# State-space branch, latent attention and MLP over two token sequences

A Trainium2 kernel in Tile, and a series of changes to it. Each change is traced through the code, then its result is given.

The kernel splits the fp32 operands given to `mm3` into a high and a low `F32R` part, and `mm3` adds three TensorE matmuls in PSUM. `ssm` runs 32 groups through sorted timed events: `prep` builds matrices for each pair of groups on GpSimd and TensorE, and `group` rotates, scans and multiplies one group. `latents` and `qkv` project the tokens and store keys, values and queries; a `Later` queue delays the evacuations of their matmuls from PSUM by a counted number of steps. Tile tracks reads and writes and gives each tag its pool's slots, so a tile's first write waits until the slot's earlier holder has been read for the last time. `ssm` yields `"manual"` before its event loop, and `MANUAL` lists PE, Activation, DVE, Pool and SP, so those queues follow the order in which the code writes the instructions.

## The kernel

This version passes the check below. Parts that the changes do not touch are left out, as marked.

~~~python
from contextlib import ExitStack
import numpy as np
import concourse.bass as bass
import concourse.tile as tile
from concourse import mybir
F32 = mybir.dt.float32
F32R = mybir.dt.float32r
AF = mybir.ActivationFunctionType
ALU = mybir.AluOpType
AX = mybir.AxisListType
PSUM = bass.MemoryType.PSUM
D = 1024
TP, TS = 512, 2048
T = TP + TS
NB = T // 512
H = 8
G = 32
EPS = 1e-6
SCALE = 1.0 / float(np.sqrt(96.0))
NJ = 322
FF = 4096
NG = 2
ENG = mybir.EngineType
ATT_COST = 1.2
PRE_COST = 1.28
WAIT = 7
DVE_SUM = (2, 4)
POOL_X = ()
GLU_AT = 20
GLU_LAG = 0.0
QB = 1
SPARE = True
PT = 2
MX = 3
HB = 10
SSM_COST = 6.5
V_AT = 6
UR = 3
QR = 2
E_STT = False
N2, N3 = 10, 6
K_AT = 2
S0, S1 = 5, 30
PREP_AT = 11.0
GLU_COST = 2.6
R_COST = 5.2
Q_COST = 1.0
FX, FU, FM = True, True, True
X_POOL = False
QK_COST = 0.87
ES = 16
EW = [w for w in (8, 16, 32, 64, 128, 256) if w >= ES]
SLOT = 0.5
SSM_P = 9.8
QKV = [("k", 0), ("q", 4), ("v", 0), ("q", 5), ("k", 1), ("v", 1), ("q", 0), ("k", 2), ("v", 2), ("q", 1),
       ("k", 3), ("v", 3), ("q", 2), ("q", 3)]
UH = 10
QO = 2
QP = 3
CX = 4
CB = 1
A1_COST = 5.2
DEC_SB = True
SPY = 1
MANUAL = (ENG.PE, ENG.Activation, ENG.DVE, ENG.Pool, ENG.SP)
def order(n):
    return np.arange(n).reshape(n // 8, 8).T.reshape(-1)
def result(gen):
    while True:
        try:
            next(gen)
        except StopIteration as e:
            return e.value
def paced(state):
    while state:
        s = min(state, key=lambda s: s[:2])
        try:
            r = next(s[2])
        except StopIteration:
            state.remove(s)
            continue
        s[0] += r
        yield r
class Later:
    def __init__(self):
        self.due = []
    def __bool__(self):
        return bool(self.due)
    def add(self, n, f):
        while len(self.due) < n:
            self.due.append([])
        self.due[n - 1].append(f)
    def step(self):
        for f in self.due.pop(0) if self.due else ():
            f()
class Weights:
    DMA, HI, LO = 6, 4, 3
    def __init__(self, build, pool, raw_pool, srcs):
        self.build, self.pool, self.raw_pool, self.srcs = build, pool, raw_pool, srcs
        self.raw, self.tiles = {}, {}
        self.n = [0, 0, 0]
        self.clock = self.used = 0
    def load(self, upto):
        while self.n[0] < min(upto, len(self.srcs)):
            raw = self.raw_pool.tile([128, 4, 128], F32, tag="wr", name="wr")
            self.build.dma(raw, self.srcs[self.n[0]][0])
            self.raw[self.n[0]] = raw
            self.n[0] += 1
    def cast(self, upto):
        while self.n[1] < min(upto, len(self.srcs)):
            i = self.n[1]
            self.load(i + 1)
            wh = self.pool.tile([128, 4, 128], F32R, tag="wh", name="wh")
            wl = self.pool.tile([128, 4, 128], F32R, tag="wl", name="wl")
            self.build.hi(wh, self.raw[i])
            self.tiles[i] = (wh, wl)
            self.n[1] += 1
    def rest(self, upto):
        while self.n[2] < min(upto, len(self.srcs)):
            i = self.n[2]
            self.cast(i + 1)
            wh, wl = self.tiles[i]
            self.build.lo(wl, self.raw.pop(i), wh, self.srcs[i][1])
            self.n[2] += 1
    def tick(self):
        c = self.clock
        if c % 1 == 0:
            self.rest(int(c) + self.LO)
        else:
            self.cast(int(c) + self.HI)
            self.load(int(c) + self.DMA)
        self.clock += 0.5
    def take(self):
        self.rest(self.used + 1)
        self.used += 1
        return self.tiles.pop(self.used - 1)
class Build:
    def __init__(self, tc, ins, outs):
        self.tc, self.nc, self.i, self.o = tc, tc.nc, ins, outs
        self.spare = None
    def dma(self, out, in_):
        self.nc.sync.dma_start(out=out, in_=in_)
    def hi(self, out, in_, **kw):
        self.nc.scalar.activation(out, in_, AF.Copy, **kw)
    def lo(self, out, in_, hi, eng=None):
        (eng or self.nc.vector).tensor_tensor(out, in_, hi.bitcast(F32), ALU.subtract)
    def mm3(self, ps, wh, wl, xh, xl, start=True, stop=True):
        mm = self.nc.tensor.matmul
        mm(ps, wh, xh, start=start, stop=False)
        mm(ps, wh, xl, start=False, stop=False)
        mm(ps, wl, xh, start=False, stop=stop)
    def pool(self, es, side, name, bufs, psum=False):
        kw = {"space": PSUM} if psum else {}
        return es.enter_context(self.tc.tile_pool(name=name, bufs=bufs, side=side, **kw))
    def constants(self, pool):
        nc = self.nc
        self.ones = pool.tile([128, 128], F32, name="ones")
        nc.vector.memset(self.ones, 1.0)
        self.ident = pool.tile([128, 128], F32, name="ident")
        self.dma(self.ident, self.i["ident"])
        self.mhalf = pool.tile([128, 1], F32, name="mhalf")
        nc.vector.memset(self.mhalf, -0.5)
        self.gains = pool.tile([128, 36], F32, name="gains")
# ... lines 164 to 168 left out
    def rstd(self, sq, dim, ps_pool, sp, ptag, keep=None, by=None):
        nc = self.nc
        n = sq.shape[-1] // 128
        st = ps_pool.tile([128, n], F32, tag=ptag, name="stat")
        for j in range(n):
            nc.tensor.matmul(st[:, j:j + 1], sq[:, 128 * j:128 * j + 128], self.ones[:, 0:1], start=True, stop=True)
        c = sp.tile([128, n], F32, tag="stcol", name="stcol") if keep is None else keep
# ... lines 176 to 187 left out
        r = ps_pool.tile([128, 128 * n], F32, tag=ptag, name="rstd")
# ... lines 189 to 192 left out
    def load_w(self, pool, raw_pool, name, nk, cols, step, gains=None, between=None):
        wh = pool.tile([128, nk, cols], F32R, name=name + "h")
        wl = pool.tile([128, nk, cols], F32R, name=name + "l")
        for k in range(0, nk, step):
            raw = raw_pool.tile([128, step, cols], F32, tag="wraw", name="wraw")
# ... lines 198 to 210 left out
    def ssum(self, x, n, sp, tag):
        nc = self.nc
        w = x.shape[-1]
        sq = sp.tile([128, n, w], F32, tag=tag, name=tag)
        for k in range(n):
            nc.scalar.activation(sq[:, k], x[:, k], AF.Square)
        m = n
        while m > 1:
            m //= 2
            nc.gpsimd.tensor_tensor(sq[:, 0:m], sq[:, 0:m], sq[:, m:2 * m], ALU.add)
        return sq[:, 0]
    def project_u(self, es):
        nc = self.nc
        S = "right"
# ... lines 225 to 233 left out
        def split_x(k):
            h_ = xp.tile([128, 512], F32R, tag="xh", name="xh")
            l_ = xp.tile([128, 512], F32R, tag="xl", name="xl")
            self.hi(h_, x[:, k])
            self.lo(l_, x[:, k], h_)
            xh.append(h_)
            xl.append(l_)
        def first_x(k):
            self.dma(x[:, k], self.i["xT"][:, k, 0:512])
            split_x(k)
        x = xr.tile([128, 8, 512], F32, tag="x", name="x")
        wh, wl = self.load_w(wp, rp, "w_u", 8, 512, 1, self.g1, first_x)
        yield 0.0
        for b in range(NB):
            if b:
                x = xr.tile([128, 8, 512], F32, tag="x", name="x")
# ... lines 250 to 254 left out
            acc = sp.tile([128, 512], F32, tag="acc", name="acc", bufs=2)
            add = nc.vector if b in DVE_SUM else nc.gpsimd
            for k in range(8):
                sq = acc if k == 0 else sp.tile([128, 512], F32, tag="sq", name="sq", bufs=4)
# ... lines 259 to 262 left out
            rs = sp.tile([128, 512], F32, tag="rs", name="rs", bufs=2)
            nc.scalar.activation(rs, r, AF.Copy)
            self.dma(self.rs1[b:b + 1], rs[0:1])
            for ms in ((0, 1), (2, 3)):
                todo = [(m, pm.tile([128, 512], F32, tag="mm", name="mm")) for m in ms]
# ... lines 268 to 271 left out
                for m, ps in todo:
                    o = op.tile([128, 512], F32, tag="o", name="o")
# ... lines 274 to 276 left out
    def store_u(self, m, t0, o):
        n = o.shape[1]
        if t0 < TP:
            d, j = self.uT[m][:, t0 // 64:(t0 + n) // 64, 0:64], 64
        else:
            d, j = self.uT[m][:, (t0 - TP) // 256:(t0 - TP + n) // 256, 64:320], 256
        self.dma(d, o.rearrange("p (t j) -> p t j", j=j))
    def project_qkv(self, es):
        nc = self.nc
        S = "right"
# ... lines 287 to 291 left out
        with ExitStack() as es_c:
# ... lines 293 to 299 left out
            def load_x(n):
                if n < 2 * NB:
                    xs[n] = []
                    for k in range(0, 8, 2):
                        x = xr.tile([128, 2, 256], F32, tag="x", name="x")
                        self.dma(x, self.i["xT"][:, k:k + 2, 256 * n:256 * n + 256])
                        xs[n] += [x[:, 0], x[:, 1]]
            def latents(b):
                later = Later()
                rs = cp.tile([128, 512], F32, tag="rs", name="rs")
                self.dma(rs, self.rs1[b:b + 1].to_broadcast([128, 512]))
                for n in (2 * b, 2 * b + 1):
                    t0 = 256 * (n % 2)
                    x, xh, xl = xs.pop(n), [], []
                    for k in range(8):
                        h_ = xp.tile([128, 256], F32R, tag="xh", name="xh")
                        l_ = xp.tile([128, 256], F32R, tag="xl", name="xl")
# ... lines 317 to 321 left out
                        yield 0.4
                    later.step()
                    load_x(n + 1)
                    for m in (2, 0, 1, 3):
                        mm = 64 if m == 3 else 128
                        ps = pm.tile([128, 512], F32, tag="mm", name="mm")[0:mm, 0:256]
                        w_ = slice(128 * m, 128 * m + mm)
                        for k in range(8):
                            self.mm3(ps, wh[:, k, w_], wl[:, k, w_], xh[k], xl[k], k == 0, k == 7)
                            if k % 2:
                                later.step()
                                yield 0.65
                        if n == 2 * b:
# ... lines 335 to 338 left out
                            c[b][m] = sp.tile([128, 512], F32, tag=f"c{m}", name=f"c{m}", bufs=2 if m == 3 else 1)
                        def out(m=m, mm=mm, ps=ps, t0=t0):
                            d = c[b][m][0:mm, t0:t0 + 256]
                            if m < 3:
                                self.hi(d, ps)
                            else:
                                nc.vector.tensor_tensor(d, ps, rs[0:mm, t0:t0 + 256], ALU.mult)
                        later.add(1, out)
                while later:
                    later.step()
                    yield 0.4
            load_x(0)
# ... lines 351 to 356 left out
    def qkv(self, b, c, normed, sp, op, pm, weights):
        nc = self.nc
        V, S, GP = nc.vector, nc.scalar, nc.gpsimd
# ... lines 360 to 362 left out
        c = c.pop(b)
        def step(cost):
            later.step()
            return cost
        tok = slice(b * 512, (b + 1) * 512)
        cq_t = sp.tile([128, 512], F32, tag="cos", name="cos")
        sn_t = sp.tile([128, 512], F32, tag="sin", name="sin")
        sk_t = sp.tile([64, 512], F32, tag="sik", name="sik")
# ... lines 371 to 373 left out
        tmp = lambda n: sp.tile([128, 512], F32, tag=f"r{n}", name=f"r{n}")
        sq = [tmp(n) for n in range(3)]
        for k in (2, 0, 1):
            S.activation(sq[k], c[k], AF.Square)
            yield 0.5
        GP.tensor_tensor(sq[0], sq[0], sq[1], ALU.add)
        split = {}
        for n, (ks, gains, dim) in enumerate((((2,), self.gkv, 128), ((0, 1), self.gq, 256))):
# ... lines 382 to 389 left out
            for j, k in enumerate(ks):
                ch = sp.tile([128, 512], F32R, tag=f"ch{k}", name=f"ch{k}")
                cl = sp.tile([128, 512], F32R, tag=f"cl{k}", name=f"cl{k}")
                V.scalar_tensor_tensor(c[k], c[k], gains[:, j:j + 1], r, ALU.mult, ALU.mult)
                split[k] = ch, cl
                later.add(1, lambda ch=ch, k=k: self.hi(ch, c[k]))
                later.add(2, lambda cl=cl, ch=ch, k=k: self.lo(cl, c[k], ch))
                yield step(0.8)
        for _ in range(3):
            yield step(0.6)
        normed[0] = b
        (ckh, ckl), cq = split[2], [split[0], split[1]]
        turn = [0]
        def put(ps, tile_, h_, l_, view, store):
            turn[0] += 1
            if turn[0] % PT:
                later.add(1, lambda: self.hi(h_, view(ps)))
                later.add(2, lambda: self.lo(l_, view(ps), h_))
            else:
                o = op.tile([128, 512], F32, tag="ev", name="ev")
                later.add(1, lambda: S.activation(o, ps, AF.Copy))
                later.add(1, lambda: self.hi(h_, view(o)))
                later.add(2, lambda: self.lo(l_, view(o), h_, GP))
            later.add(4, lambda: store(tile_.bitcast(F32)))
        def put_rows(ps, store, n=128):
            o = op.tile([n, 2, 512], F32R, tag="qk", name="qk")
            put(ps, o, o[:, 0], o[:, 1], lambda x: x, store)
        kr = c[3]
        t1, t2 = tmp(0)[0:32], tmp(1)[0:32]
        ko = op.tile([32, 2, 512], F32R, tag="ro", name="kro", bufs=1)
        V.tensor_tensor(t1, kr[0:32], cq_t[0:32], ALU.mult)
        V.tensor_tensor(t2, kr[32:64], sk_t[32:64], ALU.mult)
        V.tensor_tensor(t1, t1, t2, ALU.add)
        later.add(1, lambda: self.hi(ko[:, 0], t1))
        later.add(2, lambda: self.lo(ko[:, 1], t1, ko[:, 0]))
        later.add(4, lambda: self.dma(self.Kr[b], ko.bitcast(F32)))
        yield step(1.2)
        rp_ = []
        for kind, m in QKV:
            ps = pm.tile([128, 512], F32, tag="mm", name="mm")
            if kind == "k":
                self.mm3(ps, kvh[:, 0, cols(m)], kvl[:, 0, cols(m)], ckh, ckl)
                put_rows(ps, lambda o, m=m: self.dma(self.Ks[b][2 * m:2 * m + 2], o))
            elif kind == "v":
                tt = slice(m * 128, (m + 1) * 128)
                self.mm3(ps, ckh[:, tt], ckl[:, tt], kvh[:, 0, 512:], kvl[:, 0, 512:])
                vo = op.tile([128, 4, 4, 64], F32R, tag="qk", name="vo")
                put(ps, vo, vo[:, :, 1:3], vo[:, :, 0:4:3],
                    lambda x: x.rearrange("p (a e d) -> p a e d", a=4, e=2),
                    lambda o, m=m: self.dma(self.Vs[b][m], o.rearrange("p a (e s) d -> p (a e) (s d)", e=2)))
            else:
                for k in range(2):
                    self.mm3(ps, uqh[:, k, cols(m)], uql[:, k, cols(m)], *cq[k], k == 0, k == 1)
                if m < 4:
                    put_rows(ps, lambda o, m=m: self.dma(self.Qs[b][2 * m:2 * m + 2, 0:64], o))
                else:
                    c_, s_ = tmp(2 * m - 8), tmp(2 * m - 7)
                    later.add(1, lambda c_=c_, ps=ps: V.tensor_tensor(c_, ps, cq_t, ALU.mult))
                    later.add(1, lambda s_=s_, ps=ps: V.tensor_tensor(s_, ps, sn_t, ALU.mult))
                    rp_.append((c_, s_))
                    if m == 5:
                        (c1, s1), (c2, s2) = rp_
                        later.add(2, lambda: GP.tensor_tensor(c1, c1, s2, ALU.subtract))
                        later.add(2, lambda: GP.tensor_tensor(c2, c2, s1, ALU.add))
                        def rope(r_, x):
                            o = op.tile([128, 2, 512], F32R, tag="ro", name="qr", bufs=1)
                            self.hi(o[:, 0], x)
                            later.add(1, lambda: self.lo(o[:, 1], x, o[:, 0], GP))
                            later.add(3, lambda: self.dma(self.Qs[b][:, 64 + 16 * r_:80 + 16 * r_], o.bitcast(F32)))
                        later.add(4, lambda: rope(0, c1))
                        later.add(8, lambda: rope(1, c2))
            yield step(1.1)
            yield step(1.1)
        while later:
            yield step(0.8)
    def cmul(self, outr, outi, ar, ai, br, bi, t, engs, conj=False):
        e1, e2 = engs
        t1, t2 = t
        e1.tensor_tensor(t1, ar, br, ALU.mult)
        e2.tensor_tensor(t2, ai, bi, ALU.mult)
        e1.tensor_tensor(outr, t1, t2, ALU.add if conj else ALU.subtract)
        e2.tensor_tensor(t1, ai, br, ALU.mult)
        e1.tensor_tensor(t2, ar, bi, ALU.mult)
        e2.tensor_tensor(outi, t1, t2, ALU.subtract if conj else ALU.add)
    def ssm_prep(self, kp, tp):
        nc = self.nc
        V, S = nc.vector, nc.scalar
        def t32(name, pool=tp, n=32):
            return pool.tile([128, n], F32, name=name)
        par = tp.tile([128, 3, 32], F32, name="par")
# ... lines 480 to 503 left out
        P = tp.tile([128, 2, 32, 9], F32, name="P")
        tm = tp.tile([128, 2, 32, 16], F32, name="tm")
# ... lines 506 to 517 left out
        e8 = tp.tile([128, 2, 32], F32, name="e8")
# ... lines 519 to 527 left out
        self.r8 = kp.tile([128, 32], F32, name="r8")
# ... lines 529 to 531 left out
        self.pin = kp.tile([128, 2, 32, 8], F32, name="pin")
        pw = tp.tile([128, 2, 32, 8], F32, name="pw")
# ... lines 534 to 537 left out
        self.pout = kp.tile([128, 2, 32, 8], F32, name="pout")
# ... lines 539 to 548 left out
        bf = tp.tile([128, 2, 32], F32, name="bf")
# ... lines 550 to 552 left out
        B = tp.tile([128, 2, 32, 16], F32, name="B")
        self.dma(B, self.i["Bm"])
        self.bb = kp.tile([128, 2, 32, 16], F32, name="bb")
# ... lines 556 to 558 left out
        C = tp.tile([128, 2, 32, 16], F32, name="C")
        self.dma(C, self.i["Cm"])
        self.Cz = kp.tile([128, 2, 32, 2, 16], F32, name="Cz")
# ... lines 562 to 566 left out
        self.Dc = kp.tile([128, 32], F32, name="Dc")
        self.dma(self.Dc, self.i["Dm"])
        self.mask = kp.tile([128, NJ], F32, name="mask")
        self.dma(self.mask, self.i["mask"])
        self.Es = kp.tile([128, 2, 32, ES], F32, name="Es")
        self.Ek = kp.tile([128, len(EW), 3, 32], F32, name="Ek")
        E, te = self.Es, tp.tile([128, 2, 32, 16], F32, name="te")
        st_ = tp.tile([128, 2, 32], F32, name="step")
# ... lines 575 to 579 left out
        while w < 512:
# ... lines 581 to 584 left out
            else:
                n = EW.index(w)
                V.tensor_copy(self.Ek[:, n, 0:2], st_)
                V.tensor_scalar(self.Ek[:, n, 2], st_[:, 1], -1.0, None, ALU.mult)
            t1, nx = t32("sqe"), tp.tile([128, 2, 32], F32, tag="nx", name="nx")
            V.tensor_tensor(t1, st_[:, 1], st_[:, 1], ALU.mult)
            V.tensor_tensor(nx[:, 0], st_[:, 0], st_[:, 0], ALU.mult)
            V.tensor_tensor(nx[:, 0], nx[:, 0], t1, ALU.subtract)
            V.scalar_tensor_tensor(nx[:, 1], st_[:, 0], 2.0, st_[:, 1], ALU.mult, ALU.mult)
            V.tensor_copy(st_, nx)
            w *= 2
            yield
    def ssm(self, es):
        tc, nc = self.tc, self.nc
        V, S, GP, PE = nc.vector, nc.scalar, nc.gpsimd, nc.tensor
        L = "left"
        bp = self.pool(es, L, "sb", 1)
        wp = self.pool(es, L, "sw", 2)
        gp = self.pool(es, L, "sg", 2)
        ps_y = self.pool(es, L, "spy", 1, True)
        Ub = [bp.tile([128, NJ], F32, name=f"U{n}") for n in range(2)]
        for u in Ub:
            V.memset(u[:, 64:65], 0.0)
            V.memset(u[:, 321:322], 0.0)
        def prep(gb):
            gs = slice(NG * gb, NG * gb + NG)
            shp = [128, NG, 8, 16]
            bh = lambda x: x.unsqueeze(3).to_broadcast(shp)
            bt = lambda x: x.unsqueeze(2).to_broadcast(shp)
            flat = lambda x: x.rearrange("p c g t h -> p c g (t h)")
            t = {}
            def products(key, pool, tab, mat, sub, add):
                ar, ai = bh(tab[:, 0, gs]), bh(tab[:, 1, gs])
                br, bi = bt(mat[0]), bt(mat[1])
                def first():
                    t[key] = pool.tile([128, 2, NG, 8, 16], F32, tag=key, name=key)
                    t["tm"] = bp.tile([128, 2, NG, 8, 16], F32, tag="tm", name="tm")
                    GP.tensor_tensor(t["tm"][:, 0], ar, br, ALU.mult)
                return [first,
                        lambda: GP.tensor_tensor(t["tm"][:, 1], ai, bi, ALU.mult),
                        lambda: GP.tensor_tensor(t[key][:, 0], t["tm"][:, 0], t["tm"][:, 1], sub),
                        lambda: GP.tensor_tensor(t["tm"][:, 0], ai, br, ALU.mult),
                        lambda: GP.tensor_tensor(t["tm"][:, 1], ar, bi, ALU.mult),
                        lambda: GP.tensor_tensor(t[key][:, 1], t["tm"][:, 0], t["tm"][:, 1], add)]
            def skip():
                t["dd"] = bp.tile([128, NG, 16], F32, tag="dd", name="dd")
                V.tensor_tensor(t["dd"], self.ident[:, 0:16].unsqueeze(1).to_broadcast([128, NG, 16]),
                                self.Dc[:, gs].unsqueeze(2).to_broadcast([128, NG, 16]), ALU.mult)
                C = t["C"]
                GP.tensor_tensor(C, self.Cz[:, :, gs, 0], self.Cz[:, :, gs, 1], ALU.add)
            def kernel_rows():
                Mf = flat(t["M"])
                t["kw"] = kw = ps_y.tile([128, NG, 2, 16], F32, tag="y", name="kw")
                for g in range(NG):
                    gg = NG * gb + g
                    z = kw[0:16, g, 1]
                    PE.matmul(kw[:, g], Mf[:, 0, g], self.Cz[:, 0, gg], start=True, stop=False)
                    for c in range(2):
                        PE.matmul(z, Mf[:, c, g, 112:128], self.Cz[:, c, gg, 0], start=False, stop=False)
                    PE.matmul(z, self.ident[:, 0:16], t["dd"][:, g], start=False, stop=False)
                    PE.matmul(kw[:, g], Mf[:, 1, g], self.Cz[:, 1, gg], start=False, stop=True)
            def rows_out():
                t["ws"] = bp.tile([128, NG, 2, 16], F32, tag="ws", name="ws")
                V.tensor_copy(t["ws"], t["kw"])
            W = self.Wd[gb]
            def store():
                for g in range(NG):
                    st0 = W[g].rearrange("k r h -> r k h")
                    self.dma(st0[7:15], t["ws"][:, g, 1])
                    self.dma(st0[0:7], t["ws"][0:112, g, 0])
            def spread():
                t["T"] = wp.tile([128, NG, 128], F32, tag="T", name="T")
                for g in range(NG):
                    src = bass.AP(tensor=W.tensor, offset=W.offset + g * 3840, ap=[[16, 8], [240, 16], [1, 128]])
                    self.dma(t["T"][:, g], src)
            def turn():
                t["tr"] = ps_y.tile([128, 2, NG, 128], F32, tag="y", name="tr")
                for c in range(2):
                    for g in range(NG):
                        PE.transpose(t["tr"][:, c, g], flat(t["M"])[:, c, g], self.ident)
            def turned():
                t["Mt"] = wp.tile([128, 2, NG, 128], F32, tag="Mt", name="Mt")
                self.hi(t["Mt"], t["tr"])
            t["C"] = C = bp.tile([128, 2, NG, 16], F32, tag=f"C{gb % 2}", name="C")
            m = products("M", bp, self.pin, (self.bb[:, 0, gs], self.bb[:, 1, gs]), ALU.subtract, ALU.add)
            o = products("O", wp, self.pout, (C[:, 0], C[:, 1]), ALU.subtract, ALU.add)
            stages = [(-5 + n, f) for n, f in enumerate(m)] + [(1.5, skip)]
            stages += [(4, kernel_rows), (6, rows_out), (8, store), (12, spread), (14, turn), (16, turned)]
            stages += [(2.5 + 1.2 * n, f) for n, f in enumerate(o)]
            return t, sorted(stages, key=lambda s: s[0])
        def group(gg, t):
            g = gg % NG
            m_, g8 = gg // 8, gg % 8
            U = Ub[gg % 2]
            s = {}
            def load():
                src = self.uT[m_][16 * g8:16 * g8 + 16].rearrange("h t j -> t h j")
                self.dma(U[:, 0:64], src[:, :, 0:64])
                self.dma(U[:, 65:321], src[:, :, 64:320])
            def start():
                s["E"] = gp.tile([128, 3, NJ], F32, tag="E", name="E")
                S.activation(s["E"][:, 0:2, 0:ES], self.Es[:, :, gg], AF.Copy)
            def scaled(n):
                w = EW[n]
                k = min(w, NJ - w)
                E = s["E"]
                er, ei, en = (self.Ek[:, n, c, gg:gg + 1] for c in range(3))
                s["te"] = te = bp.tile([128, 2, 2, 128], F32, tag="te", name="te")
                S.activation(te[:, 1, 0, 0:k], E[:, 1, 0:k], AF.Copy, scale=en)
                S.activation(te[:, 1, 1, 0:k], E[:, 0, 0:k], AF.Copy, scale=ei)
                S.activation(te[:, 0, :, 0:k], E[:, 0:2, 0:k], AF.Copy, scale=er)
            def doubled(n):
                w = EW[n]
                k = min(w, NJ - w)
                GP.tensor_tensor(s["E"][:, 0:2, w:w + k], s["te"][:, 0, :, 0:k], s["te"][:, 1, :, 0:k], ALU.add)
            def rest():
                S.activation(s["E"][:, 2], s["E"][:, 1], AF.Copy, scale=-1.0)
            def decay():
                s["dec"] = gp.tile([128, NJ], F32, tag="dec", name="dec")
                S.activation(s["dec"], self.mask, AF.Copy, scale=self.r8[:, gg:gg + 1])
            def inner():
                s["S"] = ps_s.tile([128, 2, 512], F32, tag="S", name="S")
                for c in range(2):
                    PE.matmul(s["S"][:, c, 0:NJ], t["Mt"][:, c, g], U, start=True, stop=True)
            def rotate():
                s["r1"] = r1 = gp.tile([128, 2, NJ], F32, tag="r1", name="r1")
                Sv, E = s["S"][:, :, 0:NJ], s["E"]
                V.tensor_tensor(r1, Sv, E[:, 0:1].to_broadcast([128, 2, NJ]), ALU.mult)
                V.tensor_tensor(Sv, Sv, E[:, 2:0:-1], ALU.mult)
                V.tensor_tensor(r1, Sv[:, ::-1], r1, ALU.add)
            def scan(back):
                dec = s["dec"]
                rf, Yf = s["r1"].rearrange("p c j -> p (c j)"), s["S"].rearrange("p c j -> p (c j)")
                if not back:
                    V.memset(Yf[:, 1:2 * NJ + 1:2 * NJ - 1], 0.0)
                for c in (1, 0) if back else (0, 1):
                    f_, e_ = slice(c * NJ, c * NJ + NJ), c * NJ + NJ
                    if back:
                        b_ = slice(e_ - 1, c * NJ - 1 if c else None, -1)
                        V.tensor_tensor_scan(Yf[64:128, b_], dec[64:128, ::-1], rf[64:128, b_], 0.0, ALU.mult, ALU.add)
                    else:
                        V.tensor_tensor_scan(Yf[0:64, 2 + c * NJ:2 + e_], dec[0:64], rf[0:64, f_], 0.0,
                                             ALU.mult, ALU.add)
            def unrotate():
                Yv = s["S"].rearrange("p c j -> p (c j)")[:, 1:2 * NJ + 1].rearrange("p (c j) -> p c j", c=2)
                E, x = s["E"], s["r1"]
                V.tensor_tensor(x, Yv, E[:, 0:1].to_broadcast([128, 2, NJ]), ALU.mult)
                V.tensor_tensor(Yv, Yv, E[:, 1:3], ALU.mult)
                V.tensor_tensor(x[:, ::-1], Yv, x[:, ::-1], ALU.add)
            def outer():
                O, x = flat(t["O"]), s["r1"]
                s["y"] = yp = ps_y.tile([128, NJ], F32, tag="y", name="yp")
                PE.matmul(yp, t["T"][:, g], U, start=True, stop=False)
                for c in range(2):
                    PE.matmul(yp, O[:, 1 - c, g], x[:, 1 - c], start=False, stop=c == 1)
            def gelu():
                s["ge"] = gp.tile([128, NJ], F32, tag="ge", name="ge")
                S.activation(s["ge"], s["y"], AF.Gelu_apprx_tanh)
            def store():
                self.dma(self.gT[m_][16 * g8:16 * g8 + 16].rearrange("h t j -> t h j"), s["ge"])
            flat = lambda x: x.rearrange("p c g t h -> p c g (t h)")
            stages = [(-8, load), (-10, start)]
            step = 9.0 / len(EW)
            for n in range(len(EW)):
                stages += [(-9.5 + step * n, lambda n=n: scaled(n)), (-9.5 + step * (n + 0.6), lambda n=n: doubled(n))]
            stages += [(-0.4, rest), (-3.2, decay), (0, inner), (2, rotate), (4.5, lambda: scan(False)),
                       (5.5, lambda: scan(True)), (6.5, unrotate), (9, outer), (11, gelu), (13, store)]
            return stages
        mats = {}
        mats[0], first = prep(0)
        for _, f in first:
            f()
        yield "manual"
        ps_s = self.pool(es, L, "sps", 2, True)
        events = []
        for gb in range(1, G // NG):
            mats[gb], stages = prep(gb)
            events += [(20 * gb - 10 + s, 1, gb, f) for s, f in stages]
        for gg in range(G):
            events += [(10 * gg + 10 + s, 0, gg, f) for s, f in group(gg, mats[gg // NG])]
        now = 0.0
        for s, _, _, f in sorted(events, key=lambda e: e[0]):
# ... lines 767 to 770 left out
    def load_glu(self, k):
        self.dma(self.w_raw, self.i["w_glu"][:, k])
        self.hi(self.w_glu[0][:, k], self.w_raw)
        self.lo(self.w_glu[1][:, k], self.w_raw, self.w_glu[0][:, k])
    def glu(self, es, wp):
        nc = self.nc
        L = "left"
# ... lines 778 to 781 left out
        bg = wp.tile([128, 4], F32, name="bg")
# ... lines 783 to 786 left out
        def load(b):
            g[b] = gp.tile([128, 4, 512], F32, tag="g", name="g", bufs=3)
            gv = g[b].rearrange("p m (t j) -> p m t j", j=(64 if b == 0 else 256))
            for m in range(4):
                if b == 0:
                    self.dma(gv[:, m], self.gT[m, :, ::-1, 0:64])
                else:
                    self.dma(gv[:, m], self.gT[m, :, 9 - 2 * b:7 - 2 * b if b < 4 else None:-1, 65:321])
        def split(b, k):
            if k == 0:
                gh[b] = gp.tile([128, 4, 512], F32R, tag="gh", name="gh")
                gl[b] = gp.tile([128, 4, 512], F32R, tag="gl", name="gl")
            self.hi(gh[b][:, k], g[b][:, k])
            later.add(1, lambda: self.lo(gl[b][:, k], g[b][:, k], gh[b][:, k]))
# ... lines 801 to 810 left out
        for b in range(NB):
            for m in range(4):
                c = slice(128 * m, 128 * m + 128)
                ps = pm.tile([128, 512], F32, tag="mm", name="mm")
# ... lines 815 to 819 left out
                th = op.tile([128, 512], F32, tag="th", name="th")
                so = op.tile([128, 512], F32, tag="so", name="so")
                def gate(m=m, th=th, so=so, b=b):
                    nc.vector.scalar_tensor_tensor(so, th, 1.0, g[b][:, m], ALU.add, ALU.mult)
# ... lines 824 to 834 left out
    def attention(self, es):
        tc, nc = self.tc, self.nc
        V, S, GP, PE = nc.vector, nc.scalar, nc.gpsimd, nc.tensor
        R = "right"
# ... lines 839 to 845 left out
        Vt = [cp.tile([128, 16, 3, 64], F32R, name=f"V{n}") for n in range(2)]
        Kt = [cp.tile([97, 4, 2, 512], F32R, name=f"K{n}") for n in range(2)]
        onesel = cp.tile([128, 2, 128], F32, name="onesel")
# ... lines 849 to 855 left out
        def load_q(job, pool=qp):
            q = pool.tile([97, 2, 2, 512], F32R, tag="q", name="q")
            (h, b, _, n), (h2, b2, _, _) = job
            src = self.Qs[b:b2 + 1, h] if n > 1 else self.Qs[b, h:h2 + 1:2]
            self.dma(q[0:96].bitcast(F32), src.rearrange("b p c j -> p b c j"))
            return q
        def load_k(e, k, r):
            self.dma(Kt[e][0:64].bitcast(F32), k.rearrange("b p c j -> p b c j"))
            self.dma(Kt[e][64:96].bitcast(F32), r.rearrange("b p c j -> p b c j"))
        def load_v(e, v):
            self.dma(Vt[e][:, :, e:e + 2].bitcast(F32), v.rearrange("b t p d -> p (b t) d"))
        def load(job):
            h = job[0][0]
            load_k(h % 2, self.Ks[1:5, h], self.Kr[1:5])
            return load_q(job)
        def load_vs(job):
            h = job[0][0]
            load_v(h % 2, self.Vs[1:5, :, :, h])
        def maxpass(job, q):
            mx = ep.tile([128, 8, 4], F32, tag="mx", name="mx", bufs=2)
            nc_ = job[0][3]
            for i in range(8):
                h, _, c0, _ = job[i // 4]
                for c in range(nc_):
                    if self.spare is not None and (4 * i + c) % 2:
                        ps = self.spare.tile([128, 512], F32, tag="p", name="m")
                    elif st["alone"] and (i + c) % MX:
                        ps = ps_s.tile([128, 512], F32, tag="s", name="m")
                    else:
                        ps = ps_m.tile([128, 512], F32, tag="m", name="m")
# ... lines 886 to 889 left out
            if nc_ > 1:
                m1 = ep.tile([128, 8], F32, tag="m1", name="m1", bufs=2)
# ... lines 892 to 895 left out
            ps = ps_m.tile([128, 512], F32, tag="m", name="mt")
            PE.transpose(ps[0:8, 0:128], m1, self.ident)
            nm = ep.tile([8, 128], F32R, tag="nm", name="nm", bufs=2)
# ... lines 899 to 903 left out
            def __init__(self, key, q, i):
                self.h, self.b, self.c0, slots = key
                self.e, self.q, self.n = self.h % 2, q[:, i], 4 * slots
                self.prev = self.acc = self.A = None
        late, ready = [], []
        st = {"n": 0, "open": None, "fin": None, "free": -1, "done": 0, "alone": False, "v": None}
        def tick(a=None, i=0):
            st["n"] += 1
            n = st["n"]
            if a is not None:
                k, q = Kt[a.e], a.q
                b, ks = a.c0 + i // 4, slice(i % 4 * 128, i % 4 * 128 + 128)
                ps = ps_s.tile([128, 512], F32, tag="s", name="s")
# ... lines 917 to 919 left out
                ph = pp.tile([128, 512], F32R, tag="ph", name="ph")
                pl = pp.tile([128, 512], F32R, tag="pl", name="pl")
# ... lines 922 to 927 left out
            for _ in range(2):
# ... lines 929 to 931 left out
                if st["open"] is not o:
# ... lines 933 to 935 left out
                    o.A = ps_a.tile([128, 512], F32, tag="A", name="A")
                    o.B = ps_a.tile([128, 512], F32, tag="B", name="B")
# ... lines 938 to 946 left out
            while late:
# ... lines 948 to 951 left out
                elif j == 1:
                    o.acc = ep.tile([128, 512], F32, tag="acc", name="acc", bufs=2)
# ... lines 954 to 959 left out
        def finish(a):
# ... lines 961 to 964 left out
            al = ep.tile([128, 512], F32, tag="al", name="al")
            bt = ep.tile([128, 512], F32, tag="bt", name="bt")
# ... lines 967 to 975 left out
        def flush():
            while late or ready or st["fin"] is not None:
                result(tick())
                yield 0.6
# ... lines 980 to 1030 left out
                    def soon(j=j):
                        qs[j + 1] = load(jobs[j + 1])
                        return maxpass(jobs[j + 1], qs[j + 1]), 34, S0, S1
# ... lines 1034 to 1037 left out
    def split(self, dst_h, dst_l, src, eng=None):
        self.hi(dst_h, src)
        self.lo(dst_l, src, dst_h, eng)
    def norm(self, xs, dim, pp, scale=1.0):
        acc = self.mt.tile([128, 512], F32, tag="acc", name="acc", bufs=1)
        for k, x in enumerate(xs):
            self.add_square(acc, x, k, scale)
            yield
        yield
        return (yield from self.rstd(acc, dim, pp, self.mt, "p"))
    def add_square(self, acc, x, k, scale=1.0):
        if k == 0:
            self.nc.scalar.activation(acc, x, AF.Square, scale=scale)
            return
        t = self.mt.tile([128, 512], F32, tag="sq", name="sq", bufs=2)
        self.nc.scalar.activation(t, x, AF.Square, scale=scale)
        self.nc.gpsimd.tensor_tensor(acc, acc, t, ALU.add)
    def mlp_pre(self, b, hx, pp, wo):
        self.spare = pp if b < 2 and SPARE else None
        nc = self.nc
        V, S, GP = nc.vector, nc.scalar, nc.gpsimd
        tok = slice(b * 512, (b + 1) * 512)
        x = hx.tile([128, 8, 512], F32, tag="xa", name="xa")
        h = hx.tile([128, 8, 512], F32R, tag="h", name="h")
        l = hx.tile([128, 8, 512], F32R, tag="l", name="l")
        cs = self.mt.tile([128, 8, 4], F32, tag="cs", name="cs", bufs=1)
# ... lines 1064 to 1073 left out
        def scale(ks, r):
            prev = None
            for k in ks:
                V.scalar_tensor_tensor(x[:, k], x[:, k], self.gm[:, k:k + 1], r, ALU.mult, ALU.mult)
                self.hi(h[:, k], x[:, k])
                if prev is not None:
                    self.lo(l[:, prev], x[:, prev], h[:, prev])
                prev = k
                yield
            self.lo(l[:, prev], x[:, prev], h[:, prev])
        def rows():
            for k in range(4):
                rr = self.mt.tile([128, 512], F32, tag="rr", name="rr", bufs=2)
                for e in range(2):
                    self.dma(rr[64 * e:64 * e + 64], dr[2 * k + e:2 * k + e + 1].to_broadcast([64, 512]))
                yield rr
# ... lines 1090 to 1103 left out
        acc = self.mt.tile([128, 512], F32, tag="acc", name="acc", bufs=1)
        self.spare = None
        for m in range(8):
            ps = pp.tile([128, 512], F32, tag="p", name="ps")
# ... lines 1108 to 1122 left out
        h = hx.tile([128, 8, 512], F32R, tag="h", name="h")
        l = hx.tile([128, 8, 512], F32R, tag="l", name="l")
        prev = None
        for k in range(8):
            t = self.mt.tile([128, 512], F32, tag="sq", name="t", bufs=2)
# ... lines 1128 to 1133 left out
    def mlp(self, b, side):
        nc = self.nc
        V, S, GP = nc.vector, nc.scalar, nc.gpsimd
        hs, ls, xa = self.streams[b]
        later = []
        todo = None
        def step():
            nonlocal todo
            for f in later.pop(0) if later else ():
                f()
            self.ws.tick()
            if todo is None:
                todo = side()
            if todo is not None:
                next(todo, None)
        def hidden():
            ps = self.mp.tile([128, 512], F32, tag="p", name="ps")
# ... lines 1151 to 1158 left out
            t = self.mt.tile([128, 512], F32, tag="t", name="t", bufs=2)
            zh = self.mz.tile([128, 512], F32R, tag="zh", name="zh")
            zl = self.mz.tile([128, 512], F32R, tag="zl", name="zl")
# ... lines 1162 to 1165 left out
        def project(zs, final):
            for m0 in (0, 4):
                ws = [self.ws.take() for _ in range(2)]
                for m in range(4):
                    step()
                    ps = self.mp.tile([128, 512], F32, tag="p", name="ps")
# ... lines 1172 to 1186 left out
        acc = self.mt.tile([128, 512], F32, tag="acc", name="acc", bufs=1)
# ... lines 1188 to 1192 left out
    def mlp_tail(self, b, pp):
        xa = self.streams[b][2]
        yield
        r = yield from self.rstd(self.sq, D, pp, self.mt, "p")
        yield
        for k in range(8):
            self.nc.vector.scalar_tensor_tensor(xa[:, k], xa[:, k], self.gf[:, k:k + 1], r, ALU.mult, ALU.mult)
            if k % 2:
                self.dma(self.o["yT"][:, k - 1:k + 1, b * 512:(b + 1) * 512], xa[:, k - 1:k + 1])
            yield
    def w_list(self, kind):
        P, V = self.nc.gpsimd, self.nc.vector
        if kind == "out":
            return [(self.i["w_out"][m][:, k:k + 4], V) for m in range(8) for k in (4, 0)]
        out = []
        nf = FF // 128
        for f in range(nf):
            out += [(self.i["w1"][f][:, k:k + 4], V if f == 0 else P) for k in (0, 4)]
            if f % 2 == 0 and f or f == nf - 1:
                f0 = f - 1 if f == nf - 1 else f - 2
                out += [(self.i["w2"][f0 + j][:, k:k + 4], V) for k in (0, 4) for j in range(2)]
        return out
    def mlps(self):
        self.streams = {}
        with ExitStack() as es, ExitStack() as es_r:
            L = "left"
# ... lines 1219 to 1228 left out
            def costed(gen):
                for c in gen:
                    yield c or PRE_COST
# ... lines 1232 to 1241 left out
                def gen():
                    if b > 1:
                        yield from self.mlp_tail(b - 1, mp)
                        yield from (None for _ in range(40))
                    if b + 1 < NB:
                        yield from self.mlp_pre(b + 1, hr if b % 2 else hl, mp, wo)
# ... lines 1248 to 1272 left out
    def left(self, upto):
        yield PREP_AT
        with ExitStack() as gl:
# ... lines 1276 to 1283 left out
            self.w_glu = [wp.tile([128, 4, 512], F32R, name="w_glu" + c) for c in "hl"]
            self.w_raw = wp.tile([128, 512], F32, name="w_raw")
# ... lines 1286 to 1289 left out
    def right(self, upto):
        self.rsc = self.rsc_pool.tile([128, NB, 4], F32, name="rsc")
# ... lines 1292 to 1335 left out
def layouts(inputs):
    f = {k: np.asarray(v) for k, v in inputs.items()}
    A = np.ascontiguousarray
# ... lines 1339 to 1359 left out
    d["cosT"] = A(np.tile(cos, (8, 1)))
    d["sinT"] = A(np.tile(sin, (8, 1)))
# ... lines 1362 to 1382 left out
def finish(yT):
    y = np.asarray(yT).transpose(1, 0, 2).reshape(D, T).T
    outs = []
    for y_, n in ((y[:TP], TP), (y[TP:], TS)):
        o = np.empty((1, n, D), np.float32)
        o[0, order(n)] = y_
        outs.append(o)
    return tuple(outs)
def kernel(**inputs):
    import concourse.bacc as bacc
    from concourse.bass_utils import run_bass_kernel_spmd
    nc = bacc.Bacc("TRN2", target_bir_lowering=False, num_devices=1)
    arrays = layouts(inputs)
    ins = {k: nc.dram_tensor(k, v.shape, mybir.dt.from_np(v.dtype), kind="ExternalInput").ap()
           for k, v in arrays.items()}
    outs = {"yT": nc.dram_tensor("yT", (128, 8, T), F32, kind="ExternalOutput").ap()}
    with tile.TileContext(nc, schedule_with_timeline_sim=True) as tc:
        Build(tc, ins, outs).run()
    r = run_bass_kernel_spmd(nc, [arrays], core_ids=[0])
    return finish(r.results[0]["yT"])
~~~

## The check

Each version is built for the chip and then run in the instruction-level simulator with its race detector on. The run must end, and the outputs must be finite and agree with the reference within bounds. A version can fail by a data race (a PSUM bank conflict among them), a semaphore race, a deadlock, NaN or inf, wrong values, a read of memory that it has not written, or a refusal by the build. The simulator fills memory that was never written with NaN and refuses most reads of bytes that still belong to an earlier tile. Tile gives a tile its slot at its first write; tiles of one tag take their slots in the order in which the code first writes them, while other ready work may be reordered; a deadlock over slots is found when the kernel is built.

## Change 1, to the kernel above

~~~diff
--- before.py
+++ after.py
@@ -51,6 +51,7 @@
 ES = 16
 EW = [w for w in (8, 16, 32, 64, 128, 256) if w >= ES]
 SLOT = 0.5
+EV = 2
 SSM_P = 9.8
 QKV = [("k", 0), ("q", 4), ("v", 0), ("q", 5), ("k", 1), ("v", 1), ("q", 0), ("k", 2), ("v", 2), ("q", 1),
        ("k", 3), ("v", 3), ("q", 2), ("q", 3)]
@@ -343,7 +344,7 @@
                                 self.hi(d, ps)
                             else:
                                 nc.vector.tensor_tensor(d, ps, rs[0:mm, t0:t0 + 256], ALU.mult)
-                        later.add(1, out)
+                        later.add(2, out)
                 while later:
                     later.step()
                     yield 0.4
@@ -444,8 +445,8 @@
                     put_rows(ps, lambda o, m=m: self.dma(self.Qs[b][2 * m:2 * m + 2, 0:64], o))
                 else:
                     c_, s_ = tmp(2 * m - 8), tmp(2 * m - 7)
-                    later.add(1, lambda c_=c_, ps=ps: V.tensor_tensor(c_, ps, cq_t, ALU.mult))
-                    later.add(1, lambda s_=s_, ps=ps: V.tensor_tensor(s_, ps, sn_t, ALU.mult))
+                    later.add(EV, lambda c_=c_, ps=ps: V.tensor_tensor(c_, ps, cq_t, ALU.mult))
+                    later.add(EV, lambda s_=s_, ps=ps: V.tensor_tensor(s_, ps, sn_t, ALU.mult))
                     rp_.append((c_, s_))
                     if m == 5:
                         (c1, s1), (c2, s2) = rp_
@@ -454,10 +455,10 @@
                         def rope(r_, x):
                             o = op.tile([128, 2, 512], F32R, tag="ro", name="qr", bufs=1)
                             self.hi(o[:, 0], x)
-                            later.add(1, lambda: self.lo(o[:, 1], x, o[:, 0], GP))
-                            later.add(3, lambda: self.dma(self.Qs[b][:, 64 + 16 * r_:80 + 16 * r_], o.bitcast(F32)))
-                        later.add(4, lambda: rope(0, c1))
-                        later.add(8, lambda: rope(1, c2))
+                            later.add(2, lambda: self.lo(o[:, 1], x, o[:, 0], GP))
+                            later.add(4, lambda: self.dma(self.Qs[b][:, 64 + 16 * r_:80 + 16 * r_], o.bitcast(F32)))
+                        later.add(EV + 3, lambda: rope(0, c1))
+                        later.add(EV + 8, lambda: rope(1, c2))
             yield step(1.1)
             yield step(1.1)
         while later:
@@ -602,7 +603,7 @@
         wp = self.pool(es, L, "sw", 2)
         gp = self.pool(es, L, "sg", 2)
         ps_y = self.pool(es, L, "spy", 1, True)
-        Ub = [bp.tile([128, NJ], F32, name=f"U{n}") for n in range(2)]
+        Ub = [bp.tile([128, NJ], F32, name=f"U{n}") for n in range(3)]
         for u in Ub:
             V.memset(u[:, 64:65], 0.0)
             V.memset(u[:, 321:322], 0.0)
@@ -618,7 +619,7 @@
                 br, bi = bt(mat[0]), bt(mat[1])
                 def first():
                     t[key] = pool.tile([128, 2, NG, 8, 16], F32, tag=key, name=key)
-                    t["tm"] = bp.tile([128, 2, NG, 8, 16], F32, tag="tm", name="tm")
+                    t["tm"] = wp.tile([128, 2, NG, 8, 16], F32, tag="tm", name="tm")
                     GP.tensor_tensor(t["tm"][:, 0], ar, br, ALU.mult)
                 return [first,
                         lambda: GP.tensor_tensor(t["tm"][:, 1], ai, bi, ALU.mult),
~~~

The change delays the latent and rope evacuations and later rope steps, adds a third `Ub` tile, and moves `tm` from `bp` to `wp`. Two things are to be checked: whether the `GP` combines of `c1` and `c2`, still queued at 2, follow the `V` products they read, and whether the first `ro` tile's store precedes the second `rope` call's first write.

With `EV = 2`, both `V` products of an entry are appended to `due[1]`. At `m == 5` the two combines, such as `later.add(2, lambda: GP.tensor_tensor(c1, c1, s2, ALU.subtract))`, are appended to that same list after them. `step` runs a list from front to back, so the combines follow the products of `c2` and `s2` in the code. `c1` and `s1` come from `("q", 4)`, two entries of two steps earlier, so their products ran four steps before. Tile makes Pool wait for those Vector writes.

Counted from `m == 5`, `rope(0, c1)` runs at `EV + 3`, which is step 5, and writes `o[:, 0]` there. `step` has already popped its list, so the inner delays 2 and 4 put `lo` at step 7 and the store at step 9. `rope(1, c2)` runs at `EV + 8`, step 10. Every use of the first `rope` call's tile therefore precedes the second tile's first write. `ko`, of the same tag, is stored in the `("q", 4)` entry, before either, so one slot suffices.

In `latents`, `out` runs one step later. It reads `ps` and, for `m == 3`, `rs`, which are written before it, and `while later` still drains it.

`U = Ub[gg % 2]` still picks two tiles; the third only receives its memsets. `tm` has two slots in `wp` instead of one, under unchanged stage times.

Verdict: it passes the check.

Result: the version passed the check.

## Change 2, on top of change 1

~~~diff
--- before.py
+++ after.py
@@ -450,8 +450,8 @@
                     rp_.append((c_, s_))
                     if m == 5:
                         (c1, s1), (c2, s2) = rp_
-                        later.add(2, lambda: GP.tensor_tensor(c1, c1, s2, ALU.subtract))
-                        later.add(2, lambda: GP.tensor_tensor(c2, c2, s1, ALU.add))
+                        later.add(EV + 1, lambda: GP.tensor_tensor(c1, c1, s2, ALU.subtract))
+                        later.add(EV + 1, lambda: GP.tensor_tensor(c2, c2, s1, ALU.add))
                         def rope(r_, x):
                             o = op.tile([128, 2, 512], F32R, tag="ro", name="qr", bufs=1)
                             self.hi(o[:, 0], x)
@@ -667,16 +667,16 @@
                 t["Mt"] = wp.tile([128, 2, NG, 128], F32, tag="Mt", name="Mt")
                 self.hi(t["Mt"], t["tr"])
             t["C"] = C = bp.tile([128, 2, NG, 16], F32, tag=f"C{gb % 2}", name="C")
-            m = products("M", bp, self.pin, (self.bb[:, 0, gs], self.bb[:, 1, gs]), ALU.subtract, ALU.add)
+            m = products("M", wp, self.pin, (self.bb[:, 0, gs], self.bb[:, 1, gs]), ALU.subtract, ALU.add)
             o = products("O", wp, self.pout, (C[:, 0], C[:, 1]), ALU.subtract, ALU.add)
-            stages = [(-5 + n, f) for n, f in enumerate(m)] + [(1.5, skip)]
-            stages += [(4, kernel_rows), (6, rows_out), (8, store), (12, spread), (14, turn), (16, turned)]
-            stages += [(2.5 + 1.2 * n, f) for n, f in enumerate(o)]
+            stages = [(-12 + n, f) for n, f in enumerate(m)] + [(-4, skip)]
+            stages += [(-1, kernel_rows), (1.5, rows_out), (4, store), (9, spread), (9, turn), (12, turned)]
+            stages += [(6 + 1.2 * n, f) for n, f in enumerate(o)]
             return t, sorted(stages, key=lambda s: s[0])
         def group(gg, t):
             g = gg % NG
             m_, g8 = gg // 8, gg % 8
-            U = Ub[gg % 2]
+            U = Ub[gg % 3]
             s = {}
             def load():
                 src = self.uT[m_][16 * g8:16 * g8 + 16].rearrange("h t j -> t h j")
@@ -744,12 +744,12 @@
             def store():
                 self.dma(self.gT[m_][16 * g8:16 * g8 + 16].rearrange("h t j -> t h j"), s["ge"])
             flat = lambda x: x.rearrange("p c g t h -> p c g (t h)")
-            stages = [(-8, load), (-10, start)]
-            step = 9.0 / len(EW)
+            stages = [(-9, load), (-10, start)]
+            step = 10.0 / len(EW)
             for n in range(len(EW)):
-                stages += [(-9.5 + step * n, lambda n=n: scaled(n)), (-9.5 + step * (n + 0.6), lambda n=n: doubled(n))]
-            stages += [(-0.4, rest), (-3.2, decay), (0, inner), (2, rotate), (4.5, lambda: scan(False)),
-                       (5.5, lambda: scan(True)), (6.5, unrotate), (9, outer), (11, gelu), (13, store)]
+                stages += [(-10 + step * n, lambda n=n: scaled(n)), (-10 + step * (n + 0.5), lambda n=n: doubled(n))]
+            stages += [(0, rest), (-3.2, decay), (0, inner), (3, rotate), (4.5, lambda: scan(False)),
+                       (5.5, lambda: scan(True)), (6.5, unrotate), (14, outer), (18, gelu), (21, store)]
             return stages
         mats = {}
         mats[0], first = prep(0)
~~~

The change queues the rope combines one step later, moves `M` to `wp`, rotates three `Ub` tiles, and reschedules the `prep` and `group` stages. Two things are to be checked: whether each `U` keeps its data until its group's `outer` before a later `load` overwrites it, and whether `kw`, `tr` and `yp` use the single `y` slot of `ps_y` without blocking one another.

Group `gg` has base time `10 * gg + 10`. Its `load` writes `U` at 10gg+1, `inner` reads it at 10gg+10 and `outer` at 10gg+24. `Ub` holds three tiles, and `U = Ub[gg % 3]` returns to the same tile with group gg+3, whose `load` is at 10gg+31. Both readers stand before that write in the code, so Tile holds the DMA behind them. The loads skip columns 64 and 321, which keep the zeros set for every `u in Ub`.

For pair `gb` the base is 20gb-10. `kw` is written at 20gb-11 and copied out at 20gb-8.5. The odd group's `yp` of two pairs back runs from 20gb-6 to its `gelu` at 20gb-2. `tr` runs from 20gb-1 to `turned` at 20gb+2, the next `yp` from 20gb+4 to 20gb+8, and the next `kw` starts at 20gb+9. Each first write follows the last read of the slot's holder, so every wait points backwards.

`tm` does overlap: `O` spans 20gb-4 to 20gb+2 and the next `M` starts at 20gb-2. `wp` gives that tag two slots. `M` overlaps too, since `turn` reads it at 20gb-1, and it also has two slots in `wp`. The rope combines, at step 3, still stand between the products at 2 and `rope(0, c1)` at 5.

Verdict: it passes the check.

Result: the version passed the check.

## Change 3, on top of change 1

~~~diff
--- before.py
+++ after.py
@@ -401,20 +401,25 @@
         normed[0] = b
         (ckh, ckl), cq = split[2], [split[0], split[1]]
         turn = [0]
-        def put(ps, tile_, h_, l_, view, store):
+        def put(ps, shape, parts, view, store):
             turn[0] += 1
-            if turn[0] % PT:
-                later.add(1, lambda: self.hi(h_, view(ps)))
-                later.add(2, lambda: self.lo(l_, view(ps), h_))
-            else:
-                o = op.tile([128, 512], F32, tag="ev", name="ev")
-                later.add(1, lambda: S.activation(o, ps, AF.Copy))
-                later.add(1, lambda: self.hi(h_, view(o)))
-                later.add(2, lambda: self.lo(l_, view(o), h_, GP))
-            later.add(4, lambda: store(tile_.bitcast(F32)))
-        def put_rows(ps, store, n=128):
-            o = op.tile([n, 2, 512], F32R, tag="qk", name="qk")
-            put(ps, o, o[:, 0], o[:, 1], lambda x: x, store)
+            via = turn[0] % PT == 0
+            t = {}
+            def first():
+                t["o"] = o = op.tile(shape, F32R, tag="qk", name="qk")
+                t["hl"] = h_, l_ = parts(o)
+                t["x"] = ps
+                if via:
+                    t["x"] = op.tile([128, 512], F32, tag="ev", name="ev")
+                    S.activation(t["x"], ps, AF.Copy)
+                self.hi(h_, view(t["x"]))
+            def second():
+                self.lo(t["hl"][1], view(t["x"]), t["hl"][0], GP if via else V)
+            later.add(EV, first)
+            later.add(EV + 1, second)
+            later.add(EV + 3, lambda: store(t["o"].bitcast(F32)))
+        def put_rows(ps, store):
+            put(ps, [128, 2, 512], lambda o: (o[:, 0], o[:, 1]), lambda x: x, store)
         kr = c[3]
         t1, t2 = tmp(0)[0:32], tmp(1)[0:32]
         ko = op.tile([32, 2, 512], F32R, tag="ro", name="kro", bufs=1)
@@ -434,8 +439,7 @@
             elif kind == "v":
                 tt = slice(m * 128, (m + 1) * 128)
                 self.mm3(ps, ckh[:, tt], ckl[:, tt], kvh[:, 0, 512:], kvl[:, 0, 512:])
-                vo = op.tile([128, 4, 4, 64], F32R, tag="qk", name="vo")
-                put(ps, vo, vo[:, :, 1:3], vo[:, :, 0:4:3],
+                put(ps, [128, 4, 4, 64], lambda o: (o[:, :, 1:3], o[:, :, 0:4:3]),
                     lambda x: x.rearrange("p (a e d) -> p a e d", a=4, e=2),
                     lambda o, m=m: self.dma(self.Vs[b][m], o.rearrange("p a (e s) d -> p (a e) (s d)", e=2)))
             else:
@@ -450,8 +454,8 @@
                     rp_.append((c_, s_))
                     if m == 5:
                         (c1, s1), (c2, s2) = rp_
-                        later.add(2, lambda: GP.tensor_tensor(c1, c1, s2, ALU.subtract))
-                        later.add(2, lambda: GP.tensor_tensor(c2, c2, s1, ALU.add))
+                        later.add(EV + 1, lambda: GP.tensor_tensor(c1, c1, s2, ALU.subtract))
+                        later.add(EV + 1, lambda: GP.tensor_tensor(c2, c2, s1, ALU.add))
                         def rope(r_, x):
                             o = op.tile([128, 2, 512], F32R, tag="ro", name="qr", bufs=1)
                             self.hi(o[:, 0], x)
@@ -667,11 +671,11 @@
                 t["Mt"] = wp.tile([128, 2, NG, 128], F32, tag="Mt", name="Mt")
                 self.hi(t["Mt"], t["tr"])
             t["C"] = C = bp.tile([128, 2, NG, 16], F32, tag=f"C{gb % 2}", name="C")
-            m = products("M", bp, self.pin, (self.bb[:, 0, gs], self.bb[:, 1, gs]), ALU.subtract, ALU.add)
+            m = products("M", wp, self.pin, (self.bb[:, 0, gs], self.bb[:, 1, gs]), ALU.subtract, ALU.add)
             o = products("O", wp, self.pout, (C[:, 0], C[:, 1]), ALU.subtract, ALU.add)
-            stages = [(-5 + n, f) for n, f in enumerate(m)] + [(1.5, skip)]
-            stages += [(4, kernel_rows), (6, rows_out), (8, store), (12, spread), (14, turn), (16, turned)]
-            stages += [(2.5 + 1.2 * n, f) for n, f in enumerate(o)]
+            stages = [(-12 + n, f) for n, f in enumerate(m)] + [(-4, skip)]
+            stages += [(-1, kernel_rows), (1.5, rows_out), (4, store), (9, spread), (9, turn), (12, turned)]
+            stages += [(6 + 1.2 * n, f) for n, f in enumerate(o)]
             return t, sorted(stages, key=lambda s: s[0])
         def group(gg, t):
             g = gg % NG
~~~

The change makes `put` create its tiles inside the delayed `first`, queues the rope combines later, moves `M` to `wp`, and shifts the `prep` stages while `group` keeps its times. Two things are to be checked: whether each `qk` tile and its `ps` stay valid through `second` and the store, and whether `kw`, `tr` and `yp` can share the one `y` slot without a circular wait.

Each `put` call has its own `t`. `first` runs at `EV`, which is 2, `second` at 3 and the store at 5, where the version it starts from used 1, 2 and 4. The span from a `qk` tile's first write to its store stays three steps. `ps` is last read in `second`, or in `first` when `via` is set, and Tile keeps its slot until then. This place holds.

`ps_y` has one slot for tag `y`. For `gb` = 1, `turn` falls at 20-10+9 = 19 and `turned` at 22. Group 0 has `outer` at 10+9 = 19 and `gelu` at 21. The sort key is the time alone and `prep` events enter the list first, so the order is `turn`, `outer`, `gelu`, `turned`.

The transposes give `tr` the only slot. The first matmul of `yp` waits until `self.hi(t["Mt"], t["tr"])` has read `tr`. That Activation instruction is written behind the `gelu` one; `MANUAL` lists `ENG.Activation`, and the Trainium skill's PSUM page calls ScalarE's queue strict FIFO. `gelu` reads `yp`, which has no slot. `yp` waits for `turned`, `turned` for `gelu`, and `gelu` for `yp`: the build deadlocks.

Verdict: it deadlocks.

Result: the version deadlocked.

~~~text
DeadlockException: Deadlock detected!
Tile yp_1859 (needed by I-1860, InstMatmult from kernel.py::742) is waiting for a slot of tag 'y' of pool 'spy' (bufs=1); all of that tag's slots are held by tr_1853.
If the tiles on a line above must be live at the same time, raise bufs= for their tag or give some of them another tag.
  line 1404, in kernel: with tile.TileContext(nc, schedule_with_timeline_sim=True) as tc:
~~~

## Change 4, on top of change 2

~~~diff
--- before.py
+++ after.py
@@ -401,20 +401,25 @@
         normed[0] = b
         (ckh, ckl), cq = split[2], [split[0], split[1]]
         turn = [0]
-        def put(ps, tile_, h_, l_, view, store):
+        def put(ps, shape, parts, view, store):
             turn[0] += 1
-            if turn[0] % PT:
-                later.add(1, lambda: self.hi(h_, view(ps)))
-                later.add(2, lambda: self.lo(l_, view(ps), h_))
-            else:
-                o = op.tile([128, 512], F32, tag="ev", name="ev")
-                later.add(1, lambda: S.activation(o, ps, AF.Copy))
-                later.add(1, lambda: self.hi(h_, view(o)))
-                later.add(2, lambda: self.lo(l_, view(o), h_, GP))
-            later.add(4, lambda: store(tile_.bitcast(F32)))
-        def put_rows(ps, store, n=128):
-            o = op.tile([n, 2, 512], F32R, tag="qk", name="qk")
-            put(ps, o, o[:, 0], o[:, 1], lambda x: x, store)
+            via = turn[0] % PT == 0
+            t = {}
+            def first():
+                t["o"] = o = op.tile(shape, F32R, tag="qk", name="qk")
+                t["hl"] = h_, l_ = parts(o)
+                t["x"] = ps
+                if via:
+                    t["x"] = op.tile([128, 512], F32, tag="ev", name="ev")
+                    S.activation(t["x"], ps, AF.Copy)
+                self.hi(h_, view(t["x"]))
+            def second():
+                self.lo(t["hl"][1], view(t["x"]), t["hl"][0], GP if via else V)
+            later.add(EV, first)
+            later.add(EV + 1, second)
+            later.add(EV + 3, lambda: store(t["o"].bitcast(F32)))
+        def put_rows(ps, store):
+            put(ps, [128, 2, 512], lambda o: (o[:, 0], o[:, 1]), lambda x: x, store)
         kr = c[3]
         t1, t2 = tmp(0)[0:32], tmp(1)[0:32]
         ko = op.tile([32, 2, 512], F32R, tag="ro", name="kro", bufs=1)
@@ -434,8 +439,7 @@
             elif kind == "v":
                 tt = slice(m * 128, (m + 1) * 128)
                 self.mm3(ps, ckh[:, tt], ckl[:, tt], kvh[:, 0, 512:], kvl[:, 0, 512:])
-                vo = op.tile([128, 4, 4, 64], F32R, tag="qk", name="vo")
-                put(ps, vo, vo[:, :, 1:3], vo[:, :, 0:4:3],
+                put(ps, [128, 4, 4, 64], lambda o: (o[:, :, 1:3], o[:, :, 0:4:3]),
                     lambda x: x.rearrange("p (a e d) -> p a e d", a=4, e=2),
                     lambda o, m=m: self.dma(self.Vs[b][m], o.rearrange("p a (e s) d -> p (a e) (s d)", e=2)))
             else:
@@ -619,7 +623,7 @@
                 br, bi = bt(mat[0]), bt(mat[1])
                 def first():
                     t[key] = pool.tile([128, 2, NG, 8, 16], F32, tag=key, name=key)
-                    t["tm"] = wp.tile([128, 2, NG, 8, 16], F32, tag="tm", name="tm")
+                    t["tm"] = bp.tile([128, 2, NG, 8, 16], F32, tag="tm", name="tm")
                     GP.tensor_tensor(t["tm"][:, 0], ar, br, ALU.mult)
                 return [first,
                         lambda: GP.tensor_tensor(t["tm"][:, 1], ai, bi, ALU.mult),
~~~

The change makes `put` create its tiles inside the delayed `first`, and moves `tm` from `wp` back to the single-buffered `bp`. Two things are to be checked: whether one group's `O` products release the only `tm` slot before the next group's `M` products first write it, and whether each `ps` and `qk` slot is freed in time for the evacuations queued by `EV`.

`bp` is opened with one buffer, so tag `tm` has one slot. `products` takes a new `tm` in its `first` and uses it through all six entries. For `gb` = 1 the base is 10, and the `O` entries fall at 16, 17.2, 18.4, 19.6, 20.8 and 22. For `gb` = 2 the base is 30, and the `M` entries start at 30-12 = 18.

At 16 and 17.2 Pool writes both halves of the `O` tile's `tm`. At 18 the `M` `first` writes another `tm` and finds 0 of 1 slots free. The slot is released only after the `O` entries at 18.4 to 22, which read and rewrite the old `tm`. All are `GP.tensor_tensor` instructions. `MANUAL` lists `ENG.Pool`, and the Trainium skill's PSUM page says GpSimdE's queue is strict FIFO, so those entries stand behind the blocked write. The write waits for them and they wait for it: deadlock.

In `put`, `second` follows `first` by one step and the store follows two steps after that, so `ps` and `qk` are used in order. That place adds no circle, but its Pool evacuations stop in the same blocked queue.

Verdict: it deadlocks.

Result: the version deadlocked.

~~~text
DeadlockException: Deadlock detected!
Tile tm_1829 (needed by I-1830, InstTensorTensor from kernel.py::627) is waiting for a slot of tag 'tm' (without tag= or offset=, a tile's tag is its name) of pool 'sb' (bufs=1); all of that tag's slots are held by tm_1788.
Tile rs_1998 (needed by I-1999, InstDMACopy from kernel.py::143) is waiting for a slot of tag 'rs' (without tag= or offset=, a tile's tag is its name) of pool 'cw' (bufs=1); all of that tag's slots are held by rs_1529.
Tile yp_1949 (needed by I-1950, InstMatmult from kernel.py::742) is waiting for a slot of tag 'y' of pool 'spy' (bufs=1); all of that tag's slots are held by tr_1852.
If the tiles on a line above must be live at the same time, raise bufs= for their tag or give some of them another tag.
[cut]
~~~

## Change 5, to the kernel above

~~~diff
--- before.py
+++ after.py
@@ -666,11 +666,11 @@
                 t["Mt"] = wp.tile([128, 2, NG, 128], F32, tag="Mt", name="Mt")
                 self.hi(t["Mt"], t["tr"])
             t["C"] = C = bp.tile([128, 2, NG, 16], F32, tag=f"C{gb % 2}", name="C")
-            m = products("M", bp, self.pin, (self.bb[:, 0, gs], self.bb[:, 1, gs]), ALU.subtract, ALU.add)
+            m = products("M", wp, self.pin, (self.bb[:, 0, gs], self.bb[:, 1, gs]), ALU.subtract, ALU.add)
             o = products("O", wp, self.pout, (C[:, 0], C[:, 1]), ALU.subtract, ALU.add)
-            stages = [(-5 + n, f) for n, f in enumerate(m)] + [(1.5, skip)]
-            stages += [(4, kernel_rows), (6, rows_out), (8, store), (12, spread), (14, turn), (16, turned)]
-            stages += [(2.5 + 1.2 * n, f) for n, f in enumerate(o)]
+            stages = [(-12 + n, f) for n, f in enumerate(m)] + [(-4, skip)]
+            stages += [(-1, kernel_rows), (1.5, rows_out), (4, store), (9, spread), (9, turn), (12, turned)]
+            stages += [(6 + 1.2 * n, f) for n, f in enumerate(o)]
             return t, sorted(stages, key=lambda s: s[0])
         def group(gg, t):
             g = gg % NG
~~~

The change moves `M` from `bp` to `wp` and shifts the `prep` stages, leaving `tm` in `bp` and the `group` stages unchanged. Two things are to be checked: whether the `O` products of one `prep` and the `M` products of the next can share the single `tm` slot, and whether `kw`, `tr` and `yp` can share the single `y` slot without a circular wait.

Pool `sb` has one buffer, and both `products` calls take `tm` from `bp`. For `gb` = 1 the `O` entries run at 16, 17.2, 18.4, 19.6, 20.8 and 22. For `gb` = 2, `M` starts at 40-10-12 = 18. So the new `tm` is first written after two of the six `O` entries, while the old one holds the only slot. The four remaining entries that must finish with it are written later on the same engine. `MANUAL` lists `ENG.Pool`, so Pool stops at the write of 18 with its own releasing instructions behind it. That closes the first circle.

A second fault follows one time unit later in the `y` slot of `ps_y`. `turn` for `gb` = 1 is at 19, ahead of `outer` of group 0 at 19, because the sort is stable and `prep` events are listed first. `gelu` is at 21 and `turned` at 22. `tr` takes the slot; `yp` waits for `turned` to read `tr`; `turned` stands behind `gelu` on Activation; `gelu` needs `yp`. The Trainium skill's PSUM page gives ScalarE a strict FIFO, so this circle closes too. Either one stops the build.

Verdict: it deadlocks.

Result: the version deadlocked.

~~~text
DeadlockException: Deadlock detected!
Tile tm_1830 (needed by I-1831, InstTensorTensor from kernel.py::622) is waiting for a slot of tag 'tm' (without tag= or offset=, a tile's tag is its name) of pool 'sb' (bufs=1); all of that tag's slots are held by tm_1789.
Tile yp_1857 (needed by I-1858, InstMatmult from kernel.py::737) is waiting for a slot of tag 'y' of pool 'spy' (bufs=1); all of that tag's slots are held by tr_1851.
If the tiles on a line above must be live at the same time, raise bufs= for their tag or give some of them another tag.
  line 1399, in kernel: with tile.TileContext(nc, schedule_with_timeline_sim=True) as tc:
~~~

## Change 6, on top of change 2

~~~diff
--- before.py
+++ after.py
@@ -401,20 +401,25 @@
         normed[0] = b
         (ckh, ckl), cq = split[2], [split[0], split[1]]
         turn = [0]
-        def put(ps, tile_, h_, l_, view, store):
+        def put(ps, shape, parts, view, store):
             turn[0] += 1
-            if turn[0] % PT:
-                later.add(1, lambda: self.hi(h_, view(ps)))
-                later.add(2, lambda: self.lo(l_, view(ps), h_))
-            else:
-                o = op.tile([128, 512], F32, tag="ev", name="ev")
-                later.add(1, lambda: S.activation(o, ps, AF.Copy))
-                later.add(1, lambda: self.hi(h_, view(o)))
-                later.add(2, lambda: self.lo(l_, view(o), h_, GP))
-            later.add(4, lambda: store(tile_.bitcast(F32)))
-        def put_rows(ps, store, n=128):
-            o = op.tile([n, 2, 512], F32R, tag="qk", name="qk")
-            put(ps, o, o[:, 0], o[:, 1], lambda x: x, store)
+            via = turn[0] % PT == 0
+            t = {}
+            def first():
+                t["o"] = o = op.tile(shape, F32R, tag="qk", name="qk")
+                t["hl"] = h_, l_ = parts(o)
+                t["x"] = ps
+                if via:
+                    t["x"] = op.tile([128, 512], F32, tag="ev", name="ev")
+                    S.activation(t["x"], ps, AF.Copy)
+                self.hi(h_, view(t["x"]))
+            def second():
+                self.lo(t["hl"][1], view(t["x"]), t["hl"][0], GP if via else V)
+            later.add(EV, first)
+            later.add(EV + 1, second)
+            later.add(EV + 3, lambda: store(t["o"].bitcast(F32)))
+        def put_rows(ps, store):
+            put(ps, [128, 2, 512], lambda o: (o[:, 0], o[:, 1]), lambda x: x, store)
         kr = c[3]
         t1, t2 = tmp(0)[0:32], tmp(1)[0:32]
         ko = op.tile([32, 2, 512], F32R, tag="ro", name="kro", bufs=1)
@@ -434,8 +439,7 @@
             elif kind == "v":
                 tt = slice(m * 128, (m + 1) * 128)
                 self.mm3(ps, ckh[:, tt], ckl[:, tt], kvh[:, 0, 512:], kvl[:, 0, 512:])
-                vo = op.tile([128, 4, 4, 64], F32R, tag="qk", name="vo")
-                put(ps, vo, vo[:, :, 1:3], vo[:, :, 0:4:3],
+                put(ps, [128, 4, 4, 64], lambda o: (o[:, :, 1:3], o[:, :, 0:4:3]),
                     lambda x: x.rearrange("p (a e d) -> p a e d", a=4, e=2),
                     lambda o, m=m: self.dma(self.Vs[b][m], o.rearrange("p a (e s) d -> p (a e) (s d)", e=2)))
             else:
~~~

The change makes `put` create its `qk` and `ev` tiles inside the delayed `first` and queues `second` and the store relative to `EV`. Two things are to be checked: whether each `ps` is held until `first` and `second` have read it without stalling later matmuls on `mm` slots, and whether each `qk` tile's store is queued before a later `first` needs its slot.

Each `QKV` entry writes its matmuls and then runs two steps, and `later.step()` runs before each `yield`. `first` is queued at `EV` = 2, the entry's own second step. `second` is queued at 3, the next entry's first step. The next entry's matmuls are therefore written just before `second`, with no yield between them. `second` depends only on the earlier `ps` and on what `first` wrote, and the next `ps` is not read before that entry's own second step. Should a matmul wait for an `mm` slot while the previous entry's `ps` holds one, the one reader of that `ps` written behind it is the Vector subtraction in `second`, whose inputs all stand ahead of it, so no circle forms. With `via` set, `ps` is already released by the copy in `first`.

A `qk` tile is first written at step 2 and stored at `EV + 3`, step 5. The next entry's tile is written at step 4, and the one after it at step 6, behind that store. At most two tiles overlap. The version it starts from wrote at 1 and stored at 4, so the span of three steps and the overlap are the same. The `ev` tile is last read at 3, and the next `via` entry writes at 6 or later. `while later` drains the tail.

Verdict: it passes the check.

Result: the version passed the check.
